# A change to a kernel

A Trainium2 kernel in Tile. Each change is traced through the code before it is run; then its result is given, and at the end why.

## The inputs

From the reference program:

~~~python
D_MODEL = 2048
BATCH = 1
SEQ = 256
DEPTH = 1
HEAD_DIM = 128
NORM_EPS = 1e-6
SB_HEADS = 8
SB_WIDTH = SB_HEADS * HEAD_DIM
SB_BLOCK = 128
CONV_WIDTH = 1024
CONV_KERNEL = 31
SGU_WIDTH = 1024
SGU_GROUPS = 8
SGU_CHUNK = 128
DIL_PATTERNS = ((128, 1), (512, 4), (2048, 16))
DIL_NGROUPS = 3
DIL_SLOTS = 8
DIL_WIDTH = DIL_SLOTS * HEAD_DIM
DIL_BLOCK = 128
N_BRANCH = 4
BRANCH_WIDTH = 1024
IN_SIZES = (SB_WIDTH, SB_WIDTH, SB_WIDTH, SB_WIDTH,
            CONV_WIDTH, CONV_WIDTH, CONV_WIDTH,
            SGU_WIDTH, SGU_WIDTH, SGU_WIDTH,
            DIL_NGROUPS * DIL_WIDTH, DIL_NGROUPS * DIL_WIDTH,
            DIL_WIDTH, DIL_WIDTH)
IN_WIDTH = 18432
kernel_name = "hybrid_sb_conv_sgu_dilated_block"
_first_inputs = setup_inputs
_narrow_inputs = setup_inputs
~~~

The reference program's inputs, by name, type and shape:

~~~text
x: float32 [1, 256, 2048]
norm_g: float32 [1, 2048]
w_in: float32 [1, 2048, 18432]
conv_w: float32 [1, 31, 1024]
conv_b: float32 [1, 1024]
conv_ln_g: float32 [1, 1024]
conv_ln_b: float32 [1, 1024]
sgu_ln_g: float32 [1, 1024]
sgu_ln_b: float32 [1, 1024]
sgu_w: float32 [1, 8, 128, 128]
sgu_b: float32 [1, 8, 128]
w_branch: float32 [1, 4, 1024, 2048]
w_gate: float32 [1, 2048, 8192]
b_gate: float32 [1, 8192]
w_out: float32 [1, 2048, 2048]
final_g: float32 [2048]
~~~

## The kernel

This version passes the check below. Parts that the changes do not touch are left out, as marked.

~~~python
from contextlib import ExitStack
import numpy as np
import concourse.bass as bass
import concourse.tile as tile
from concourse import mybir
from concourse._compat import with_exitstack
F32 = mybir.dt.float32
F32R = mybir.dt.float32r
AF = mybir.ActivationFunctionType
ALU = mybir.AluOpType
AX = mybir.AxisListType
P = 128
S = 256
D = 2048
KD = D // P
BW = 1024
KB = BW // P
NH = 8
TAPS = 31
EPS = 1e-6
SCALE = 128 ** -0.5
NEG = -1.0e30
SPLIT_AHEAD = 100
CONV_BEHIND = 100
OFF = dict(a_q=0, a_k=1024, a_v=2048, a_g=3072, b_a=4096, b_b=5120, b_g=6144,
           c_u=7168, c_v=8192, c_g=9216, d_q=10240, d_k=13312, d_v=16384, d_g=17408)
BRANCH = dict(a=0, b=1, c=2, d=3)
def weight_plan():
    plan = []
    for n in ("b_a", "b_b", "b_g", "a_q", "a_k", "a_g", "c_u", "c_g", "d_g", "d_q", "d_k"):
        plan += [("in", OFF[n] // P + i) for i in range(24 if n in ("d_q", "d_k") else 8)]
    for n in ("d_v", "a_v", "c_v"):
        plan += [("inN", OFF[n] // 512 + c, q) for c in range(2) for q in range(4)]
    plan += [("gateN", g, q) for g in range(16) for q in range(4)]
    plan += [("brN", b, c, q) for b in range(4) for c in range(4) for q in range(2)]
    plan += [("out", c, q) for c in range(4) for q in range(4)]
    return plan
C_ID, C_ONE, C_SEL, C_NEGM, C_TRI = 0, 128, 256, 272, 656
C_K = 272
C_N = 784
V_NG, V_CW, V_CB, V_LG, V_LB = 0, 16, 264, 272, 280
V_N = 288
@with_exitstack
def hybrid_block(ctx: ExitStack, tc, w, x, xT, vec, bg, cst, dmask, sgu_wT, sgu_lg, sgu_lb, sgu_b, final_g, out):
    nc = tc.nc
    V, A, T = nc.vector, nc.scalar, nc.tensor
    cp = ctx.enter_context(tc.tile_pool(name="cst", bufs=1))
    big = ctx.enter_context(tc.tile_pool(name="big", bufs=1))
    s_p = ctx.enter_context(tc.tile_pool(name="s", bufs=4))
    ph_p = ctx.enter_context(tc.tile_pool(name="ph", bufs=2))
    v_p = ctx.enter_context(tc.tile_pool(name="v", bufs=1))
    st_p = ctx.enter_context(tc.tile_pool(name="st", bufs=6))
    hi_p = ctx.enter_context(tc.tile_pool(name="hi", bufs=3))
    lo_p = ctx.enter_context(tc.tile_pool(name="lo", bufs=2))
    ev_p = ctx.enter_context(tc.tile_pool(name="ev", bufs=2))
    qk_p = ctx.enter_context(tc.tile_pool(name="qk", bufs=4))
    so_p = ctx.enter_context(tc.tile_pool(name="so", bufs=5))
    sm_p = ctx.enter_context(tc.tile_pool(name="sm", bufs=2))
    dr_p = ctx.enter_context(tc.tile_pool(name="dr", bufs=1, space=bass.MemoryType.DRAM))
    ps_x = ctx.enter_context(tc.tile_pool(name="psx", bufs=1, space=bass.MemoryType.PSUM))
    ps_n = ctx.enter_context(tc.tile_pool(name="psn", bufs=2, space=bass.MemoryType.PSUM))
    ps_t = ctx.enter_context(tc.tile_pool(name="pst", bufs=3, space=bass.MemoryType.PSUM))
    ps_s = ctx.enter_context(tc.tile_pool(name="pss", bufs=2, space=bass.MemoryType.PSUM))
    ctx.enter_context(tc.manual_schedule(engines={mybir.EngineType.PE}))
    index = {e: n for n, e in enumerate(weight_plan())}
    used = set()
    def load_weights(expect, pieces=1, between=None, again=False):
        assert again == (expect in used), expect
        used.add(expect)
        st = st_p.tile([P, 2048], F32, tag="st", name="st")
        n = 2048 // pieces
        for c in range(pieces):
            nc.sync.dma_start(st[:, c * n:(c + 1) * n], w[index[expect]][:, c * n:(c + 1) * n])
            if between is not None:
                between(c)
        return st
    def split(hi, lo, src):
        A.activation(hi, src, AF.Copy)
        V.tensor_sub(lo, src, hi.bitcast(F32))
    def new_hi():
        return hi_p.tile([P, 2048], F32R, tag="hi", name="hi")[:]
    def new_lo():
        return lo_p.tile([P, 2048], F32R, tag="lo", name="lo")[:]
    def split_tile(st):
        hi, lo = new_hi(), new_lo()
        with tc.high_priority(SPLIT_AHEAD):
            split(hi, lo, st[:])
        return hi, lo
    def next_weights(expect):
        return split_tile(load_weights(expect))
    pending = []
    def later(n, fn):
        pending.append([n, fn])
    def tick():
        due = []
        for e in list(pending):
            e[0] -= 1
            if e[0] <= 0:
                pending.remove(e)
                due.append(e[1])
        for fn in due:
            with tc.high_priority(SPLIT_AHEAD):
                fn()
    vec_sb = cp.tile([P, V_N], F32, name="vec_sb")
    nc.scalar.dma_start(vec_sb[:, 0:V_CW], vec[:, 0:V_CW])
    cst_sb = cp.tile([P, C_K], F32, name="cst_sb")
    warm = sm_p.tile([P, 2], F32, tag="rc", bufs=1, name="warm")
    nc.gpsimd.memset(warm[:], 1.0)
    A.activation(warm[:], warm[:], AF.Copy)
    ident = cst_sb[:, C_ID:C_ID + P]
    ones = cst_sb[:, C_ONE:C_ONE + P]
    def phase(name, dtype=F32):
        return ph_p.tile([P, 2048], dtype, tag="ph", name=name)
    def rsqrt(dst, src, n, shape):
        w = shape[1]
        sc = ev_p.tile([P, 2, w], F32, tag="rs" if w == S else f"rs{w}", bufs=1, name="rs")
        vp, sq = sc[:, 0, :], sc[:, 1, :]
        V.tensor_scalar(vp, src, 1.0 / n, EPS, op0=ALU.mult, op1=ALU.add)
        A.activation(sq, vp, AF.Sqrt)
        V.reciprocal(dst, sq)
        if shape[1] == 1:
            V.scalar_tensor_tensor(sq, dst, vp, dst, op0=ALU.mult, op1=ALU.mult)
        else:
            V.tensor_mul(sq, dst, dst)
            V.tensor_mul(sq, sq, vp)
        V.tensor_scalar(sq, sq, -0.5, 1.5, op0=ALU.mult, op1=ALU.add)
        V.tensor_mul(dst, dst, sq)
    xt = [phase(f"xt{i}")[:].rearrange("p (k t) -> p k t", k=KB) for i in range(2)]
    xuh = [s_p.tile([P, KB, S], F32R, tag="s", name=f"xuh{i}") for i in range(2)]
    xul = [s_p.tile([P, KB, S], F32R, tag="s", name=f"xul{i}") for i in range(2)]
    xhl = big.tile([P, KD, 2 * S], F32R, tag="xhl", name="xhl")
    rstd = sm_p.tile([P, S], F32, tag="mean", bufs=1, name="rstd")
    rstd_n = cp.tile([P, 2], F32, name="rstd_n")
    def load_x(k, n):
        nc.sync.dma_start(xt[k // 8][:, k % 8:k % 8 + n, :], xT[:, k:k + n, :])
    def norm_g(k):
        return vec_sb[:, V_NG + k:V_NG + k + 1]
    def split_x(k):
        h, l = xuh[k // 8][:, k % 8, :], xul[k // 8][:, k % 8, :]
        A.activation(h, xt[k // 8][:, k % 8, :], AF.Copy, scale=norm_g(k))
        V.scalar_tensor_tensor(l, xt[k // 8][:, k % 8, :], norm_g(k), h.bitcast(F32), op0=ALU.mult, op1=ALU.subtract)
    def make_h():
        nc.sync.dma_start(cst_sb[:], cst[:, 0:C_K])
        red, rd2 = (so_p.tile([P, 2, S], F32, tag="so", name=n) for n in ("red", "rd2"))
        for q in range(4):
            part = st_p.tile([P, 4, S], F32, tag="st", name="xsq")[:]
            A.activation(part, xt[q // 2][:, 4 * (q % 2):4 * (q % 2) + 4, :], AF.Square)
            V.tensor_reduce((red if q < 2 else rd2)[:, q % 2, :], part.rearrange("p k t -> p t k"), axis=AX.X, op=ALU.add)
        V.tensor_add(red[:], red[:], rd2[:])
        pst = ps_s.tile([P, 512], F32, tag="s", name="pst")
        psn = ps_s.tile([P, 512], F32, tag="s", name="psn")
        T.matmul(pst[:, :S], ones, red[:, 0, :], start=True, stop=False)
        T.matmul(pst[:, :S], ones, red[:, 1, :], start=False, stop=True)
        rsqrt(rstd[:], pst[:, :S], float(D), [P, S])
        for q in range(4):
            for k in range(4 * q, 4 * q + 4):
                xk = xt[k // 8][:, k % 8, :]
                V.scalar_tensor_tensor(xk, xk, norm_g(k), rstd[:], op0=ALU.mult, op1=ALU.mult)
            ks = slice(4 * q, 4 * q + 4)
            split(xhl[:, ks, 0:S], xhl[:, ks, S:2 * S], xt[q // 2][:, 4 * (q % 2):4 * (q % 2) + 4, :])
        for b in range(2):
            T.matmul(psn[:, b:b + 1], rstd[0:1, b * P:(b + 1) * P], ones[0:1, 0:1], start=True, stop=True)
        V.tensor_copy(rstd_n[:], psn[:, 0:2])
    def mm_t(ps, weights, rhs):
        hi, lo = weights
        for k in range(KD):
            o = k * P
            def full(start, stop):
                T.matmul(ps[:], hi[:, o:o + P], rhs[:, k, :], start=start, stop=stop)
            def half():
                T.matmul(ps[:, 0:S], lo[:, o:o + P], rhs[:, k, 0:S], start=False, stop=False)
            if k < KD - 1:
                full(k == 0, False)
                half()
            else:
                half()
                full(False, True)
    def ft(name, i):
        return ("in", OFF[name] // P + i)
    def proj_t(e0, e1, funcs=(None, None), n=0):
        dst = qk_p.tile([P, 2, S], F32, tag="qk", name="dst")
        for j, e in enumerate((e0, e1)):
            ps = ps_t.tile([P, 512], F32, tag="t", name="ps")
            mm_t(ps, next_weights(e), xhl)
            with tc.high_priority(SPLIT_AHEAD):
                bt = ev_p.tile([P, S], F32, tag="bt", name="bt")
                A.activation(bt[:], ps[:, S:2 * S], AF.Copy)
                V.tensor_add(dst[:, j, :], ps[:, 0:S], bt[:])
                if funcs[j] is not None:
                    A.activation(dst[:, j, :], dst[:, j, :], funcs[j])
            step((n + 1) // 2 if j == 0 else n // 2)
        tick()
        return dst
    def mm_n(ps, weights, k0, lh, first, last, tbs=(0, 1)):
        hi, lo = weights
        for kk in range(4):
            o = kk * 512
            for tb in tbs:
                st = first and kk == 0
                sp = last and kk == 3
                T.matmul(ps[tb][:], lh(k0 + kk, 0, tb), hi[:, o:o + 512], start=st, stop=False)
                T.matmul(ps[tb][:], lh(k0 + kk, 0, tb), lo[:, o:o + 512], start=False, stop=False)
                T.matmul(ps[tb][:], lh(k0 + kk, 1, tb), hi[:, o:o + 512], start=False, stop=sp)
    def n_banks(i, name):
        pool, tag = ((ps_n, "n"), (ps_t, "t"))[i % 2]
        return [pool.tile([P, 512], F32, tag=tag, name=name) for _ in range(2)]
    def xu_lh(k, part, tb):
        return (xul if part else xuh)[k // 8][:, k % 8, tb * P:(tb + 1) * P]
    def first_weights(q, expect):
        if q == 0:
            st = load_weights(expect, 4, lambda c: load_x(2 * c, 2) if c < 2 else None)
        elif q == 1:
            st = load_weights(expect, 2, lambda c: load_x(4 + 4 * c, 4))
        else:
            st = load_weights(expect, 1, lambda c: load_x(12, 4) if q == 2 else None)
        n = 512 if q == 0 else 1024
        hi, lo = new_hi(), new_lo()
        for o in range(0, 2048, n):
            for k in range(n // 512):
                split_x(4 * q + o // 512 + k)
            split(hi[:, o:o + n], lo[:, o:o + n], st[:, o:o + n])
        return hi, lo
    sx = {}
    def make_sx():
        def quarter(k0, t0, name):
            q = st_p.tile([P, KB, P], F32, tag="st", name=name)
            V.tensor_add(q[:], xhl[:, k0:k0 + KB, t0:t0 + P].bitcast(F32), xhl[:, k0:k0 + KB, S + t0:S + t0 + P].bitcast(F32))
            return q
        def put(name, src):
            t = s_p.tile([P, 2, KB, P], F32R, tag="s", name=name)
            split(t[:, 0], t[:, 1], src)
            sx[name] = t
# ... lines 233 to 244 left out
    def x_part(name):
        if name in ("a11", "a12", "a22"):
            k0, t0 = (0 if name == "a11" else KB), (P if name == "a22" else 0)
            return lambda k, part: xhl[:, k0 + k, part * S + t0:part * S + t0 + P]
        return lambda k, part: sx[name][:, part, k, :]
    def group(expect, sink, bias=None):
        def tile_of(c, h, j):
            e = expect(c, 2 * h + j)
            return load_weights(e, again=e in used)
        def half(ps, st, name, j, first, last):
            lh = x_part(name)
            hi, lo = split_tile(st)
            for kk in range(4):
                k, o = 4 * j + kk, kk * 512
                for i, (part, w_) in enumerate(((0, hi), (0, lo), (1, hi))):
                    T.matmul(ps[:], lh(k, part), w_[:, o:o + 512], start=first and j == kk == i == 0,
                             stop=last and j == 1 and kk == 3 and i == 2, skip_group_check=name not in ("a11", "s1", "a12"))
        def add_to(st, other):
            with tc.high_priority(SPLIT_AHEAD):
                V.tensor_add(st[:], st[:], other[:])
        def keep(ps, name):
            t = so_p.tile([P, 512], F32, tag="so", name=name)
            with tc.high_priority(SPLIT_AHEAD):
                A.activation(t[:], ps[:], AF.Copy)
            return t
        def done(tb, c, op, a, b, t):
            with tc.high_priority(SPLIT_AHEAD):
                if op is not None:
                    op(t[:], a[:], b[:])
                sink(tb, c, t, op is not None)
        X = ps_x.tile([P, 512], F32, tag="x", name="X")
# ... lines 276 to 283 left out
        Z = ps_n.tile([P, 512], F32, tag="n", name="Z")
# ... lines 285 to 307 left out
        Y = ps_n.tile([P, 512], F32, tag="n", name="Y")
# ... lines 309 to 319 left out
    queue = []
    def step(n=1):
        while n > 0 and queue:
            try:
                next(queue[0])
                n -= 1
            except StopIteration:
                queue.pop(0)
    g_dr = dr_p.tile([4, 2, P, D], F32, name="g_dr")
    y_dr = {b: dr_p.tile([P, KB, S], F32, name=f"y_dr_{b}") for b in BRANCH}
    m_dr = dr_p.tile([2, P, D], F32, name="m_dr")
    bgr = cp.tile([P, 512], F32R, name="bgr")
    sel = cp.tile([P, 16], F32R, name="sel")
    def gate_bias():
        b0 = so_p.tile([P, 512], F32, tag="so", name="b0")
        b1 = so_p.tile([P, 512], F32, tag="so", name="b1")
        nc.gpsimd.dma_start(b0[:], bg[0])
        nc.gpsimd.dma_start(b1[:], bg[1])
        V.tensor_add(b0[:], b0[:], b1[:])
        A.activation(sel[:], cst_sb[:, C_SEL:C_SEL + 16], AF.Copy)
        A.activation(bgr[:], b0[:], AF.Copy)
        V.tensor_sub(bgr[32:64, :], b0[32:64, :], bgr[32:64, :].bitcast(F32))
    def gate_group(b, cc):
        bi = BRANCH[b]
        def sink(tb, c, t, in_sbuf):
            g = t if in_sbuf else so_p.tile([P, 512], F32, tag="so", name="g")
            A.activation(g[:], t[:], AF.Sigmoid)
            o = (2 * cc + c) * 512
            nc.gpsimd.dma_start(g_dr[bi, tb, :, o:o + 512], g[:])
        return group(lambda c, q: ("gateN", bi * 4 + 2 * cc + c, q), sink, bias=bi * 2 + cc)
    def v_group(name, func):
        def sink(tb, c, t, in_sbuf):
            if name not in vs:
                vs[name] = new_v(name)
            A.activation(vs[name][:, tb, c * 512:(c + 1) * 512], t[:], func)
        return group(lambda c, q: ("inN", OFF[name] // 512 + c, q), sink)
    vs = {}
    def new_v(name):
        return v_p.tile([P, 2, BW], F32, tag="v", name=name)
    def put_y(b, h, n, src):
        nc.gpsimd.dma_start(y_dr[b][:, h:h + n, :], src)
    def branch(b, first=False, sink=None, n=0):
        bi = BRANCH[b]
        yf = st_p.tile([P, 2048], F32, tag="st", name="yf")
        nc.sync.dma_start(yf[:], y_dr[b][:].rearrange("p k t -> p (k t)"))
        yhl = [phase(n, F32R) for n in ("yh", "yl")]
        with tc.high_priority(SPLIT_AHEAD):
            split(yhl[0][:], yhl[1][:], yf[:])
        def y_lh(k, part, tb):
            o = k * S + tb * P
            return yhl[part][:, o:o + P]
        for c in range(4):
            psy = n_banks(1 if queue else c, "psy")
            for q in range(2):
                mm_n(psy, next_weights(("brN", bi, c, q)), 4 * q, y_lh, q == 0, q == 1)
                step(n)
            tick()
            o = c * 512
            for tb in range(2):
                g = so_p.tile([P, 512], F32, tag="so", name="gl")
                nc.gpsimd.dma_start(g[:], g_dr[bi, tb, :, o:o + 512])
                V.tensor_mul(g[:], psy[tb][:], g[:])
                if not first:
                    m = so_p.tile([P, 512], F32, tag="so", name="ml")
                    nc.gpsimd.dma_start(m[:], m_dr[tb, :, o:o + 512])
                    V.tensor_add(g[:], g[:], m[:])
                if sink is None:
                    nc.gpsimd.dma_start(m_dr[tb, :, o:o + 512], g[:])
                else:
                    sink(c, tb, g)
    vd = new_v("vd")
    for c in range(2):
        ps = n_banks(c, "psv")
        for q in range(4):
            e = ("inN", OFF["d_v"] // 512 + c, q)
            mm_n(ps, next_weights(e) if c else first_weights(q, e), 4 * q, xu_lh, q == 0, q == 3)
        if c == 0:
            make_h()
        for tb in range(2):
            A.activation(vd[:, tb, c * 512:(c + 1) * 512], ps[tb][:], AF.Copy, scale=rstd_n[:, tb:tb + 1])
    nc.gpsimd.dma_start(vec_sb[:, V_CW:], vec[:, V_CW:])
    gate_bias()
    glu = s_p.tile([P, KB, S], F32, tag="s", name="glu")
    cv = s_p.tile([P, KB, S], F32, tag="s", name="cv")
    taps = [(i, lag) for i in range(8) for lag in range(TAPS)]
    def conv(n):
        for _ in range(min(n, len(taps))):
            i, lag = taps.pop(0)
            t = V_CW + i * TAPS + TAPS - 1 - lag
            wc = vec_sb[:, t:t + 1]
            dst, src = cv[:, i, lag:S], glu[:, i, 0:S - lag]
            with tc.high_priority(-CONV_BEHIND):
                if lag == 0:
                    V.tensor_scalar(dst, src, wc, vec_sb[:, V_CB + i:V_CB + i + 1], op0=ALU.mult, op1=ALU.add)
                else:
                    V.scalar_tensor_tensor(dst, src, wc, dst, op0=ALU.mult, op1=ALU.add)
    for i in range(8):
        ab = proj_t(ft("b_a", i), ft("b_b", i), (None, AF.Sigmoid))
        V.tensor_mul(glu[:, i, :], ab[:, 0, :], ab[:, 1, :])
        conv(8)
    ph = [phase(f"ph_d{i}")[:] for i in range(2)]
    dmv, e0, pT = ph[0][:, 0:1152], ph[0][:, 1152:1536].rearrange("p (g t) -> p g t", g=3), ph[0][:, 1536:1920]
    e1 = ph[1][:, 0:768].rearrange("p (g t) -> p g t", g=3)
    nc.gpsimd.dma_start(dmv, dmask)
    def d_head(h, sg, n):
        sm = sm_p.tile([P, 16], F32, tag="sm", name="sm")
        def scores(g, qk, qs):
            s = ps_s.tile([P, 512], F32, tag="s", name="s")
            T.matmul(s[:, 0:P], qk[:, 0, 0:P], qk[:, 1, 0:P], start=True, stop=True)
            hi, lo = qs
            T.matmul(s[:, P:P + S], hi[:, 0, P:S], hi[:, 1, :], start=True, stop=False)
            T.matmul(s[:, P:P + S], hi[:, 0, P:S], lo[:, 1, :], start=False, stop=False)
            T.matmul(s[:, P:P + S], lo[:, 0, P:S], hi[:, 1, :], start=False, stop=True)
            V.tensor_tensor_reduce(e0[:, g, :], s[:, 0:P], dmv[:, g * P:(g + 1) * P], 1.0, -3.0e38,
                                   op0=ALU.add, op1=ALU.max, accum_out=sm[:, g:g + 1])
            V.tensor_tensor_reduce(e1[:, g, :], s[:, P:P + S], dmv[:, 384 + g * S:384 + (g + 1) * S], 1.0, -3.0e38,
                                   op0=ALU.add, op1=ALU.max, accum_out=sm[:, 3 + g:4 + g])
            if g == 2:
                softmax()
        def softmax():
            V.tensor_reduce(sm[:, 6:8], sm[:, 0:6].rearrange("p (b g) -> p b g", b=2), axis=AX.X, op=ALU.max)
            V.tensor_scalar(sm[:, 8:10], sm[:, 6:8], -SCALE, None, op0=ALU.mult)
            for b, e in enumerate((e0, e1)):
                A.activation(e, e, AF.Exp, bias=sm[:, 8 + b:9 + b], scale=SCALE, accum_out=sm[:, 10 + b:11 + b])
            V.reciprocal(sm[:, 12:14], sm[:, 10:12])
            for b, e in enumerate((e0, e1)):
                V.tensor_add(e[:, 0, :], e[:, 0, :], e[:, 1, :])
                V.tensor_add(e[:, 0, :], e[:, 0, :], e[:, 2, :])
                V.tensor_scalar(e[:, 0, :], e[:, 0, :], sm[:, 12 + b:13 + b], None, op0=ALU.mult)
            later(1, transpose)
        def transpose():
            pp = ps_s.tile([P, 512], F32, tag="s", name="pp")
            T.transpose(pp[:, 0:P], e0[:, 0, :], ident)
            T.transpose(pp[:, P:2 * P], e1[:, 0, 0:P], ident)
            T.transpose(pp[:, 2 * P:3 * P], e1[:, 0, P:S], ident)
            A.activation(pT, pp[:, 0:384], AF.Copy)
            later(1, values)
        def values():
            o = ps_s.tile([P, 512], F32, tag="s", name="o")
            T.matmul(o[:, 0:S], vd[:, 0, h * P:(h + 1) * P], pT[:, 0:S], start=True, stop=False)
            T.matmul(o[:, P:S], vd[:, 1, h * P:(h + 1) * P], pT[:, S:384], start=False, stop=True)
            V.tensor_mul(sg[:, h % 2, :], o[:, 0:S], sg[:, h % 2, :])
            if h % 2:
                put_y("d", h - 1, 2, sg[:])
        for g in range(3):
            qk = proj_t(ft("d_q", 8 * g + h), ft("d_k", 8 * g + h), n=n)
            conv(8)
            qs = [qk_p.tile([P, 2, S], F32R, tag=n, bufs=1, name=n) for n in ("qh", "ql")]
            with tc.high_priority(SPLIT_AHEAD):
                split(qs[0][:], qs[1][:], qk[:])
            later(1, lambda g=g, qk=qk, qs=qs: scores(g, qk, qs))
    def bc8(ap):
        return ap.unsqueeze(1).to_broadcast([P, KB, S])
    def chan_red(src):
        red = ev_p.tile([P, S], F32, tag="bt", name="red")
        V.tensor_reduce(red[:], src.rearrange("p c t -> p t c"), axis=AX.X, op=ALU.add)
        return red
    def chan_sum(red):
        ps = ps_s.tile([P, 512], F32, tag="s", name="pcs")
        T.matmul(ps[:, 0:S], ones, red[:], start=True, stop=True)
        return ps
    def conv_norm():
        red = chan_red(cv[:])
        later(1, lambda: conv_norm2(red))
    def conv_norm2(red):
        pm = chan_sum(red)
        mean = sm_p.tile([P, S], F32, tag="mean", bufs=1, name="mean")
        A.activation(mean[:], pm[:, 0:S], AF.Copy, scale=1.0 / BW)
        V.tensor_sub(cv[:], cv[:], bc8(mean[:]))
        csq = s_p.tile([P, KB, S], F32, tag="s", name="csq")
        A.activation(csq[:], cv[:], AF.Square)
        red = chan_red(csq[:])
        later(1, lambda: conv_norm3(red))
    def conv_norm3(red):
        pv = chan_sum(red)
        rs = sm_p.tile([P, S], F32, tag="mean", bufs=1, name="rs")
        rsqrt(rs[:], pv[:, 0:S], float(BW), [P, S])
        V.tensor_mul(cv[:], cv[:], bc8(rs[:]))
        for i in range(8):
            A.activation(cv[:, i, :], cv[:, i, :], AF.Silu, bias=vec_sb[:, V_LB + i:V_LB + i + 1],
                         scale=vec_sb[:, V_LG + i:V_LG + i + 1])
        put_y("b", 0, KB, cv[:])
        make_sx()
    for h0 in range(0, NH, 2):
        sg = proj_t(ft("d_g", h0), ft("d_g", h0 + 1), (AF.Silu, AF.Silu))
        conv(8)
        if h0 == 6:
            conv(len(taps))
            conv_norm()
            queue += [gate_group("d", 0), gate_group("d", 1), v_group("a_v", AF.Copy)]
        d_head(h0, sg, 0)
        d_head(h0 + 1, sg, 6 if h0 == 6 else 0)
    for i in range(0, 8, 2):
        bg = proj_t(ft("b_g", i), ft("b_g", i + 1), (AF.Silu, AF.Silu), n=6)
        cn = qk_p.tile([P, 2, S], F32, tag="qk", name="cn")
        nc.gpsimd.dma_start(cn[:], y_dr["b"][:, i:i + 2, :])
        V.tensor_mul(bg[:], bg[:], cn[:])
        put_y("b", i, 2, bg[:])
    while queue:
        step()
    queue += [gate_group(b, cc) for b in "ba" for cc in range(2)]
    branch("d", first=True, n=1)
    va = vs["a_v"]
    ph, pr = phase("ph_a")[:], phase("pr_a", F32R)[:]
    negm, tri = ph[:, 0:384], ph[:, 384:512]
    zm, sp = (ph[:, 512 + 768 * i:1280 + 768 * i].rearrange("p (j t) -> p j t", j=2) for i in range(2))
    sph, spl = (pr[:, 256 + 768 * i:1024 + 768 * i].rearrange("p (j t) -> p j t", j=2) for i in range(2))
    tri_r, ones_r = pr[:, 0:P], pr[:, P:2 * P]
    nc.gpsimd.dma_start(ph[:, 0:512], cst[:, C_NEGM:C_NEGM + 512])
    A.activation(tri_r, tri, AF.Copy)
    A.activation(ones_r, ones, AF.Copy)
    def a_pair(h0):
        sg = proj_t(ft("a_g", h0), ft("a_g", h0 + 1), (AF.Silu, AF.Silu), n=4)
        def scores(j, qk):
            z = ps_s.tile([P, 512], F32, tag="s", name="z")
            T.matmul(z[:, 0:S], qk[:, 1, 0:P], qk[:, 0, :], start=True, stop=True)
            T.matmul(z[:, S:384], qk[:, 1, P:S], qk[:, 0, P:S], start=True, stop=True)
            V.scalar_tensor_tensor(zm[:, j, :], z[:, 0:384], SCALE, negm, op0=ALU.mult, op1=ALU.add)
            if j:
                A.activation(sp, zm, AF.Abs)
                A.activation(sp, sp, AF.Exp, scale=-1.0)
                A.activation(sp, sp, AF.Ln, bias=1.0)
                V.scalar_tensor_tensor(sp, zm, 0.0, sp, op0=ALU.max, op1=ALU.add)
                split(sph, spl, sp)
                later(1, sums)
        def sums():
            for j in range(2):
                c = ps_s.tile([P, 512], F32, tag="s", name="cc")
                T.matmul(c[:, 0:384], tri_r, sph[:, j, :], start=True, stop=False)
                T.matmul(c[:, P:S], ones_r, sph[:, j, S:384], start=False, stop=False)
                T.matmul(c[:, P:S], ones_r, spl[:, j, S:384], start=False, stop=False)
                T.matmul(c[:, 0:384], tri_r, spl[:, j, :], start=False, stop=True)
                V.tensor_sub(zm[:, j, :], zm[:, j, :], c[:, 0:384])
            A.activation(zm, zm, AF.Exp)
            later(1, values)
        def values():
            o = ps_s.tile([P, 512], F32, tag="s", name="o")
            for j in range(2):
                h = h0 + j
                T.matmul(o[:, j * S:(j + 1) * S], va[:, 0, h * P:(h + 1) * P], zm[:, j, 0:S],
                         start=True, stop=False)
                T.matmul(o[:, j * S + P:(j + 1) * S], va[:, 1, h * P:(h + 1) * P], zm[:, j, S:384],
                         start=False, stop=True)
            V.tensor_mul(sg[:], o[:].rearrange("p (j t) -> p j t", j=2), sg[:])
            put_y("a", h0, 2, sg[:])
        for j in range(2):
            qk = proj_t(ft("a_q", h0 + j), ft("a_k", h0 + j), n=4)
            later(1, lambda j=j, qk=qk: scores(j, qk))
    for h0 in range(0, NH, 2):
        a_pair(h0)
    while queue:
        step()
        tick()
    while pending:
        tick()
    queue += [v_group("c_v", AF.Gelu_apprx_tanh), gate_group("c", 0), gate_group("c", 1)]
    branch("b", n=1)
    branch("a", n=1)
    swb = phase("swb")[:].rearrange("p (a h t) -> p a h t", a=2, h=NH)
    lgb = phase("lgb")[:].rearrange("p (a c) -> p a c", a=2)
    nc.gpsimd.dma_start(swb[:, 0], sgu_wT)
    nc.gpsimd.dma_start(swb[:, 1], sgu_b.unsqueeze(0).to_broadcast([P, NH, P]))
    nc.gpsimd.dma_start(lgb[:, 0], sgu_lg.to_broadcast([P, BW]))
    nc.gpsimd.dma_start(lgb[:, 1], sgu_lb.to_broadcast([P, BW]))
    nc.gpsimd.affine_select(swb[:, 0], swb[:, 0], pattern=[[0, NH], [1, P]], compare_op=ALU.is_ge, fill=0.0,
                            base=0, channel_multiplier=-1)
    vc = vs["c_v"]
    mv = sm_p.tile([P, 2, 2], F32, tag="mv", bufs=1, name="mv")
    bst = sm_p.tile([P, 2, 2, 6], F32, tag="bst", bufs=1, name="bst")
    rc = sm_p.tile([P, 2], F32, tag="rc", bufs=1, name="rc")
    for tb in range(2):
        for c in range(2):
            V.bn_stats(bst[:, tb, c, :], vc[:, tb, c * 512:(c + 1) * 512])
        V.bn_aggr(mv[:, tb, :], bst[:, tb, :, :])
    rsqrt(rc[:], mv[:, :, 1], 1.0, [P, 2])
    for tb in range(2):
        V.tensor_scalar(vc[:, tb, :], vc[:, tb, :], mv[:, tb, 0:1], rc[:, tb:tb + 1],
                        op0=ALU.subtract, op1=ALU.mult)
        V.tensor_mul(vc[:, tb, :], vc[:, tb, :], lgb[:, 0, :])
        V.tensor_add(vc[:, tb, :], vc[:, tb, :], lgb[:, 1, :])
    def c_mix(i, ug):
        pz = ps_s.tile([P, 512], F32, tag="s", name="pz")
        for tb in range(2):
            T.matmul(pz[:, tb * P:(tb + 1) * P], vc[:, tb, i * P:(i + 1) * P], swb[:, 0, i, :], start=True, stop=True)
        zt = ev_p.tile([P, 2, P], F32, tag="bt", name="zt")
        V.tensor_add(zt[:], pz[:, 0:S].rearrange("p (b t) -> p b t", b=2),
                     swb[:, 1, i, :].unsqueeze(1).to_broadcast([P, 2, P]))
        V.tensor_mul(ug[:, 0, :], ug[:, 0, :], zt[:].rearrange("p b t -> p (b t)"))
        V.tensor_mul(ug[:, 0, :], ug[:, 0, :], ug[:, 1, :])
        put_y("c", i, 1, ug[:, 0:1, :])
    for i in range(8):
        ug = proj_t(ft("c_u", i), ft("c_g", i), (AF.Gelu_apprx_tanh, AF.Silu), n=3 if i < 6 else 4)
        later(2 if i < 6 else 1, lambda i=i, ug=ug: c_mix(i, ug))
    while queue:
        step()
        tick()
    while pending:
        tick()
    mh = [s_p.tile([P, KB, S], F32R, tag="s", name=f"mh{i}") for i in range(2)]
    ml = [s_p.tile([P, KB, S], F32R, tag="s", name=f"ml{i}") for i in range(2)]
    held = {}
    def turn(c):
        for f0 in (0, 2):
            pt = ps_t.tile([P, 512], F32, tag="t", name="pt")
            for f in range(2):
                for tb in range(2):
                    o = f * S + tb * P
                    T.transpose(pt[:, o:o + P], held[c, tb][:, (f0 + f) * P:(f0 + f + 1) * P], ident)
            ks = slice(4 * (c % 2) + f0, 4 * (c % 2) + f0 + 2)
            src = pt[:].rearrange("p (f t) -> p f t", f=2)
            A.activation(mh[c // 2][:, ks, :], src, AF.Copy)
            V.tensor_sub(ml[c // 2][:, ks, :], src, mh[c // 2][:, ks, :].bitcast(F32))
    def sink_c(c, tb, g):
        held[c, tb] = g
        if tb and c:
            turn(c - 1)
    branch("c", sink=sink_c)
    fg = v_p.tile([P, D], F32, tag="v", name="fg")
    nc.gpsimd.dma_start(fg[:], final_g.to_broadcast([P, D]))
    r = [phase(f"r{i}") for i in range(2)]
    ss = sm_p.tile([P, 2, 4], F32, tag="ss", bufs=1, name="ss")
    def m_lh(k, part, tb):
        return (ml if part else mh)[k // 8][:, k % 8, tb * P:(tb + 1) * P]
    sq1 = sm_p.tile([P, 2], F32, tag="rc", bufs=1, name="sq1")
    A.activation(sq1[:], ones[:, 0:2], AF.Sqrt)
    wh = big.tile([P, 4, 2048], F32R, tag="xhl", name="wh")
    def finish(c, ps, tb):
        cs = slice(c * 512, (c + 1) * 512)
        xr = qk_p.tile([P, 512], F32, tag="qk", name="xr")
        nc.gpsimd.dma_start(xr[:], x[tb * P:(tb + 1) * P, cs])
        V.tensor_add(xr[:], ps[tb][:], xr[:])
        sq = ev_p.tile([P, 512], F32, tag="rs", bufs=1, name="sq")
        A.activation(sq[:], xr[:], AF.Square, accum_out=ss[:, tb, c:c + 1])
        V.tensor_mul(r[tb][:, cs], xr[:], fg[:, cs])
    def store(tb):
        sr = sm_p.tile([P, 1], F32, tag="sr", bufs=2, name="sr")
        V.tensor_reduce(sr[:], ss[:, tb, :], axis=AX.X, op=ALU.add)
        rf = sm_p.tile([P, 1], F32, tag="rf", bufs=2, name="rf")
        rsqrt(rf[:], sr[:], float(D), [P, 1])
        for c in range(4):
            cs = slice(c * 512, (c + 1) * 512)
            if c == 3:
                A.activation(r[tb][:, cs], r[tb][:, cs], AF.Copy, scale=rf[:])
            else:
                V.tensor_scalar(r[tb][:, cs], r[tb][:, cs], rf[:], None, op0=ALU.mult)
            (nc.scalar if c % 2 else nc.sync).dma_start(out[tb * P:(tb + 1) * P, cs], r[tb][:, cs])
    for c in range(3):
        ps = n_banks(c, "pso")
# ... lines 668 to 671 left out
        for tb in range(2):
# ... lines 673 to 675 left out
        st = load_weights(("out", 3, q))
        lo = new_lo() if q < 2 else new_hi()
# ... lines 678 to 680 left out
    ps = n_banks(1, "pso")
    for tb in range(2):
# ... lines 683 to 703 left out
    def col(a, n):
        return np.asarray(a).reshape(n, P).T
# ... lines 706 to 730 left out
def kernel(**inputs):
# ... lines 732 to 735 left out
    for name, a in _layouts(inputs).items():
        a = np.ascontiguousarray(a)
        arrays[f"in_{name}_dram"] = a
        args.append(nc.dram_tensor(f"in_{name}_dram", a.shape, mybir.dt.from_np(a.dtype), kind="ExternalInput").ap())
    args.append(nc.dram_tensor("out_0_dram", (S, D), F32, kind="ExternalOutput").ap())
# ... lines 741 to 745 left out
~~~

## The check

Each version is built for the chip and then run in the instruction-level simulator with its race detector on. The run must end, and the outputs must be finite and agree with the reference within bounds. A version can fail by a data race, a semaphore race, a deadlock, NaN or inf, wrong values, a read of memory that it has not written, or a refusal by the build. The simulator fills memory that was never written with NaN and refuses most reads of bytes that still belong to an earlier tile. Tile gives a tile its slot at its first write; tiles of one tag take their slots in the order in which the code first writes them, while other ready work may be reordered; a deadlock over slots is found when the kernel is built.

## Change 1, to the kernel above

~~~diff
--- before.py
+++ after.py
@@ -21,6 +21,7 @@
 SCALE = 128 ** -0.5
 NEG = -1.0e30
 SPLIT_AHEAD = 100
+CHAIN_AHEAD = 600
 CONV_BEHIND = 100
 OFF = dict(a_q=0, a_k=1024, a_v=2048, a_g=3072, b_a=4096, b_b=5120, b_g=6144,
            c_u=7168, c_v=8192, c_g=9216, d_q=10240, d_k=13312, d_v=16384, d_g=17408)
@@ -51,7 +52,7 @@
     v_p = ctx.enter_context(tc.tile_pool(name="v", bufs=1))
     st_p = ctx.enter_context(tc.tile_pool(name="st", bufs=6))
     hi_p = ctx.enter_context(tc.tile_pool(name="hi", bufs=3))
-    lo_p = ctx.enter_context(tc.tile_pool(name="lo", bufs=2))
+    lo_p = ctx.enter_context(tc.tile_pool(name="lo", bufs=3))
     ev_p = ctx.enter_context(tc.tile_pool(name="ev", bufs=2))
     qk_p = ctx.enter_context(tc.tile_pool(name="qk", bufs=4))
     so_p = ctx.enter_context(tc.tile_pool(name="so", bufs=5))
@@ -99,7 +100,7 @@
                 pending.remove(e)
                 due.append(e[1])
         for fn in due:
-            with tc.high_priority(SPLIT_AHEAD):
+            with tc.high_priority(CHAIN_AHEAD):
                 fn()
     vec_sb = cp.tile([P, V_N], F32, name="vec_sb")
     nc.scalar.dma_start(vec_sb[:, 0:V_CW], vec[:, 0:V_CW])
@@ -113,7 +114,8 @@
         return ph_p.tile([P, 2048], dtype, tag="ph", name=name)
     def rsqrt(dst, src, n, shape):
         w = shape[1]
-        sc = ev_p.tile([P, 2, w], F32, tag="rs" if w == S else f"rs{w}", bufs=1, name="rs")
+        sc = (so_p.tile([P, 2, w], F32, tag="so", name="rs") if w == S else
+              ev_p.tile([P, 2, w], F32, tag=f"rs{w}", bufs=1, name="rs"))
         vp, sq = sc[:, 0, :], sc[:, 1, :]
         V.tensor_scalar(vp, src, 1.0 / n, EPS, op0=ALU.mult, op1=ALU.add)
         A.activation(sq, vp, AF.Sqrt)
@@ -145,10 +147,11 @@
         for q in range(4):
             part = st_p.tile([P, 4, S], F32, tag="st", name="xsq")[:]
             A.activation(part, xt[q // 2][:, 4 * (q % 2):4 * (q % 2) + 4, :], AF.Square)
-            V.tensor_reduce((red if q < 2 else rd2)[:, q % 2, :], part.rearrange("p k t -> p t k"), axis=AX.X, op=ALU.add)
+            V.tensor_reduce((red if q < 2 else rd2)[:, q % 2, :], part.rearrange("p k t -> p t k"),
+                            axis=AX.X, op=ALU.add)
         V.tensor_add(red[:], red[:], rd2[:])
+        yield
         pst = ps_s.tile([P, 512], F32, tag="s", name="pst")
-        psn = ps_s.tile([P, 512], F32, tag="s", name="psn")
         T.matmul(pst[:, :S], ones, red[:, 0, :], start=True, stop=False)
         T.matmul(pst[:, :S], ones, red[:, 1, :], start=False, stop=True)
         rsqrt(rstd[:], pst[:, :S], float(D), [P, S])
@@ -158,9 +161,12 @@
                 V.scalar_tensor_tensor(xk, xk, norm_g(k), rstd[:], op0=ALU.mult, op1=ALU.mult)
             ks = slice(4 * q, 4 * q + 4)
             split(xhl[:, ks, 0:S], xhl[:, ks, S:2 * S], xt[q // 2][:, 4 * (q % 2):4 * (q % 2) + 4, :])
+        yield
+        psn = ps_s.tile([P, 512], F32, tag="s", name="psn")
         for b in range(2):
             T.matmul(psn[:, b:b + 1], rstd[0:1, b * P:(b + 1) * P], ones[0:1, 0:1], start=True, stop=True)
         V.tensor_copy(rstd_n[:], psn[:, 0:2])
+        yield
     def mm_t(ps, weights, rhs):
         hi, lo = weights
         for k in range(KD):
@@ -349,22 +355,26 @@
         return group(lambda c, q: ("gateN", bi * 4 + 2 * cc + c, q), sink, bias=bi * 2 + cc)
     def v_group(name, func):
         def sink(tb, c, t, in_sbuf):
-            if name not in vs:
-                vs[name] = new_v(name)
-            A.activation(vs[name][:, tb, c * 512:(c + 1) * 512], t[:], func)
+            g = t if in_sbuf else so_p.tile([P, 512], F32, tag="so", name="g")
+            if func is not None or not in_sbuf:
+                A.activation(g[:], t[:], func or AF.Copy)
+            nc.gpsimd.dma_start(v_dr[name][:, tb, c * 512:(c + 1) * 512], g[:])
         return group(lambda c, q: ("inN", OFF[name] // 512 + c, q), sink)
-    vs = {}
-    def new_v(name):
-        return v_p.tile([P, 2, BW], F32, tag="v", name=name)
+    v_dr = {n: dr_p.tile([P, 2, BW], F32, name=f"v_dr_{n}") for n in ("d_v", "a_v", "c_v")}
+    def load_v(name, h0):
+        v = v_p.tile([P, 2, 2 * P], F32, tag="v", name="v")
+        nc.gpsimd.dma_start(v[:], v_dr[name][:, :, h0 * P:(h0 + 2) * P])
+        return v
     def put_y(b, h, n, src):
         nc.gpsimd.dma_start(y_dr[b][:, h:h + n, :], src)
-    def branch(b, first=False, sink=None, n=0):
+    def branch(b, first=False, sink=None, n=0, ahead=3):
         bi = BRANCH[b]
         yf = st_p.tile([P, 2048], F32, tag="st", name="yf")
         nc.sync.dma_start(yf[:], y_dr[b][:].rearrange("p k t -> p (k t)"))
         yhl = [phase(n, F32R) for n in ("yh", "yl")]
         with tc.high_priority(SPLIT_AHEAD):
             split(yhl[0][:], yhl[1][:], yf[:])
+        step(ahead)
         def y_lh(k, part, tb):
             o = k * S + tb * P
             return yhl[part][:, o:o + P]
@@ -387,16 +397,20 @@
                     nc.gpsimd.dma_start(m_dr[tb, :, o:o + 512], g[:])
                 else:
                     sink(c, tb, g)
-    vd = new_v("vd")
+    psv = [n_banks(c, "psv") for c in range(2)]
+    for q in range(4):
+        mm_n(psv[0], first_weights(q, ("inN", OFF["d_v"] // 512, q)), 4 * q, xu_lh, q == 0, q == 3)
+    parts = make_h()
+    next(parts)
+    for q in range(4):
+        mm_n(psv[1], next_weights(("inN", OFF["d_v"] // 512 + 1, q)), 4 * q, xu_lh, q == 0, q == 3)
+        if q in (0, 2):
+            next(parts)
     for c in range(2):
-        ps = n_banks(c, "psv")
-        for q in range(4):
-            e = ("inN", OFF["d_v"] // 512 + c, q)
-            mm_n(ps, next_weights(e) if c else first_weights(q, e), 4 * q, xu_lh, q == 0, q == 3)
-        if c == 0:
-            make_h()
         for tb in range(2):
-            A.activation(vd[:, tb, c * 512:(c + 1) * 512], ps[tb][:], AF.Copy, scale=rstd_n[:, tb:tb + 1])
+            t = so_p.tile([P, 512], F32, tag="so", name="vd")
+            A.activation(t[:], psv[c][tb][:], AF.Copy, scale=rstd_n[:, tb:tb + 1])
+            nc.gpsimd.dma_start(v_dr["d_v"][:, tb, c * 512:(c + 1) * 512], t[:])
     nc.gpsimd.dma_start(vec_sb[:, V_CW:], vec[:, V_CW:])
     gate_bias()
     glu = s_p.tile([P, KB, S], F32, tag="s", name="glu")
@@ -418,18 +432,18 @@
         V.tensor_mul(glu[:, i, :], ab[:, 0, :], ab[:, 1, :])
         conv(8)
     ph = [phase(f"ph_d{i}")[:] for i in range(2)]
-    dmv, e0, pT = ph[0][:, 0:1152], ph[0][:, 1152:1536].rearrange("p (g t) -> p g t", g=3), ph[0][:, 1536:1920]
-    e1 = ph[1][:, 0:768].rearrange("p (g t) -> p g t", g=3)
+    dmv, pT = ph[0][:, 0:1152], ph[0][:, 1152:1536]
+    es = [(ph[0][:, 1536:1920], ph[1][:, 0:768]), (ph[1][:, 768:1152], ph[1][:, 1152:1920])]
+    es = [[e.rearrange("p (g t) -> p g t", g=3) for e in pair] for pair in es]
     nc.gpsimd.dma_start(dmv, dmask)
-    def d_head(h, sg, n):
+    def d_head(h, sg, vd, n):
+        h2 = h % 2
+        e0, e1 = es[h2]
         sm = sm_p.tile([P, 16], F32, tag="sm", name="sm")
-        def scores(g, qk, qs):
+        def scores(g, qk):
             s = ps_s.tile([P, 512], F32, tag="s", name="s")
             T.matmul(s[:, 0:P], qk[:, 0, 0:P], qk[:, 1, 0:P], start=True, stop=True)
-            hi, lo = qs
-            T.matmul(s[:, P:P + S], hi[:, 0, P:S], hi[:, 1, :], start=True, stop=False)
-            T.matmul(s[:, P:P + S], hi[:, 0, P:S], lo[:, 1, :], start=False, stop=False)
-            T.matmul(s[:, P:P + S], lo[:, 0, P:S], hi[:, 1, :], start=False, stop=True)
+            T.matmul(s[:, P:P + S], qk[:, 0, P:S], qk[:, 1, :], start=True, stop=True)
             V.tensor_tensor_reduce(e0[:, g, :], s[:, 0:P], dmv[:, g * P:(g + 1) * P], 1.0, -3.0e38,
                                    op0=ALU.add, op1=ALU.max, accum_out=sm[:, g:g + 1])
             V.tensor_tensor_reduce(e1[:, g, :], s[:, P:P + S], dmv[:, 384 + g * S:384 + (g + 1) * S], 1.0, -3.0e38,
@@ -446,7 +460,7 @@
                 V.tensor_add(e[:, 0, :], e[:, 0, :], e[:, 1, :])
                 V.tensor_add(e[:, 0, :], e[:, 0, :], e[:, 2, :])
                 V.tensor_scalar(e[:, 0, :], e[:, 0, :], sm[:, 12 + b:13 + b], None, op0=ALU.mult)
-            later(1, transpose)
+            later(2, transpose)
         def transpose():
             pp = ps_s.tile([P, 512], F32, tag="s", name="pp")
             T.transpose(pp[:, 0:P], e0[:, 0, :], ident)
@@ -456,18 +470,15 @@
             later(1, values)
         def values():
             o = ps_s.tile([P, 512], F32, tag="s", name="o")
-            T.matmul(o[:, 0:S], vd[:, 0, h * P:(h + 1) * P], pT[:, 0:S], start=True, stop=False)
-            T.matmul(o[:, P:S], vd[:, 1, h * P:(h + 1) * P], pT[:, S:384], start=False, stop=True)
+            T.matmul(o[:, 0:S], vd[:, 0, h2 * P:(h2 + 1) * P], pT[:, 0:S], start=True, stop=False)
+            T.matmul(o[:, P:S], vd[:, 1, h2 * P:(h2 + 1) * P], pT[:, S:384], start=False, stop=True)
             V.tensor_mul(sg[:, h % 2, :], o[:, 0:S], sg[:, h % 2, :])
             if h % 2:
                 put_y("d", h - 1, 2, sg[:])
         for g in range(3):
             qk = proj_t(ft("d_q", 8 * g + h), ft("d_k", 8 * g + h), n=n)
             conv(8)
-            qs = [qk_p.tile([P, 2, S], F32R, tag=n, bufs=1, name=n) for n in ("qh", "ql")]
-            with tc.high_priority(SPLIT_AHEAD):
-                split(qs[0][:], qs[1][:], qk[:])
-            later(1, lambda g=g, qk=qk, qs=qs: scores(g, qk, qs))
+            later(1, lambda g=g, qk=qk: scores(g, qk))
     def bc8(ap):
         return ap.unsqueeze(1).to_broadcast([P, KB, S])
     def chan_red(src):
@@ -507,19 +518,19 @@
             conv(len(taps))
             conv_norm()
             queue += [gate_group("d", 0), gate_group("d", 1), v_group("a_v", AF.Copy)]
-        d_head(h0, sg, 0)
-        d_head(h0 + 1, sg, 6 if h0 == 6 else 0)
+        vd = load_v("d_v", h0)
+        d_head(h0, sg, vd, 0)
+        d_head(h0 + 1, sg, vd, 6 if h0 == 6 else 0)
     for i in range(0, 8, 2):
         bg = proj_t(ft("b_g", i), ft("b_g", i + 1), (AF.Silu, AF.Silu), n=6)
         cn = qk_p.tile([P, 2, S], F32, tag="qk", name="cn")
         nc.gpsimd.dma_start(cn[:], y_dr["b"][:, i:i + 2, :])
         V.tensor_mul(bg[:], bg[:], cn[:])
         put_y("b", i, 2, bg[:])
-    while queue:
+    while len(queue) > 1:
         step()
     queue += [gate_group(b, cc) for b in "ba" for cc in range(2)]
     branch("d", first=True, n=1)
-    va = vs["a_v"]
     ph, pr = phase("ph_a")[:], phase("pr_a", F32R)[:]
     negm, tri = ph[:, 0:384], ph[:, 384:512]
     zm, sp = (ph[:, 512 + 768 * i:1280 + 768 * i].rearrange("p (j t) -> p j t", j=2) for i in range(2))
@@ -529,7 +540,8 @@
     A.activation(tri_r, tri, AF.Copy)
     A.activation(ones_r, ones, AF.Copy)
     def a_pair(h0):
-        sg = proj_t(ft("a_g", h0), ft("a_g", h0 + 1), (AF.Silu, AF.Silu), n=4)
+        sg = proj_t(ft("a_g", h0), ft("a_g", h0 + 1), (AF.Silu, AF.Silu), n=3)
+        va = load_v("a_v", h0)
         def scores(j, qk):
             z = ps_s.tile([P, 512], F32, tag="s", name="z")
             T.matmul(z[:, 0:S], qk[:, 1, 0:P], qk[:, 0, :], start=True, stop=True)
@@ -555,7 +567,7 @@
         def values():
             o = ps_s.tile([P, 512], F32, tag="s", name="o")
             for j in range(2):
-                h = h0 + j
+                h = j
                 T.matmul(o[:, j * S:(j + 1) * S], va[:, 0, h * P:(h + 1) * P], zm[:, j, 0:S],
                          start=True, stop=False)
                 T.matmul(o[:, j * S + P:(j + 1) * S], va[:, 1, h * P:(h + 1) * P], zm[:, j, S:384],
@@ -563,15 +575,15 @@
             V.tensor_mul(sg[:], o[:].rearrange("p (j t) -> p j t", j=2), sg[:])
             put_y("a", h0, 2, sg[:])
         for j in range(2):
-            qk = proj_t(ft("a_q", h0 + j), ft("a_k", h0 + j), n=4)
+            qk = proj_t(ft("a_q", h0 + j), ft("a_k", h0 + j), n=3)
             later(1, lambda j=j, qk=qk: scores(j, qk))
     for h0 in range(0, NH, 2):
         a_pair(h0)
+    while pending:
+        step(3)
+        tick()
     while queue:
         step()
-        tick()
-    while pending:
-        tick()
     queue += [v_group("c_v", AF.Gelu_apprx_tanh), gate_group("c", 0), gate_group("c", 1)]
     branch("b", n=1)
     branch("a", n=1)
@@ -583,7 +595,8 @@
     nc.gpsimd.dma_start(lgb[:, 1], sgu_lb.to_broadcast([P, BW]))
     nc.gpsimd.affine_select(swb[:, 0], swb[:, 0], pattern=[[0, NH], [1, P]], compare_op=ALU.is_ge, fill=0.0,
                             base=0, channel_multiplier=-1)
-    vc = vs["c_v"]
+    vc = st_p.tile([P, 2, BW], F32, tag="st", name="vc")
+    nc.gpsimd.dma_start(vc[:], v_dr["c_v"][:])
     mv = sm_p.tile([P, 2, 2], F32, tag="mv", bufs=1, name="mv")
     bst = sm_p.tile([P, 2, 2, 6], F32, tag="bst", bufs=1, name="bst")
     rc = sm_p.tile([P, 2], F32, tag="rc", bufs=1, name="rc")
@@ -597,10 +610,12 @@
                         op0=ALU.subtract, op1=ALU.mult)
         V.tensor_mul(vc[:, tb, :], vc[:, tb, :], lgb[:, 0, :])
         V.tensor_add(vc[:, tb, :], vc[:, tb, :], lgb[:, 1, :])
-    def c_mix(i, ug):
+    nc.gpsimd.dma_start(v_dr["c_v"][:], vc[:])
+    def c_mix(i, ug, vc):
+        i2 = i % 2
         pz = ps_s.tile([P, 512], F32, tag="s", name="pz")
         for tb in range(2):
-            T.matmul(pz[:, tb * P:(tb + 1) * P], vc[:, tb, i * P:(i + 1) * P], swb[:, 0, i, :], start=True, stop=True)
+            T.matmul(pz[:, tb * P:(tb + 1) * P], vc[:, tb, i2 * P:(i2 + 1) * P], swb[:, 0, i, :], start=True, stop=True)
         zt = ev_p.tile([P, 2, P], F32, tag="bt", name="zt")
         V.tensor_add(zt[:], pz[:, 0:S].rearrange("p (b t) -> p b t", b=2),
                      swb[:, 1, i, :].unsqueeze(1).to_broadcast([P, 2, P]))
@@ -608,12 +623,12 @@
         V.tensor_mul(ug[:, 0, :], ug[:, 0, :], ug[:, 1, :])
         put_y("c", i, 1, ug[:, 0:1, :])
     for i in range(8):
-        ug = proj_t(ft("c_u", i), ft("c_g", i), (AF.Gelu_apprx_tanh, AF.Silu), n=3 if i < 6 else 4)
-        later(2 if i < 6 else 1, lambda i=i, ug=ug: c_mix(i, ug))
-    while queue:
-        step()
-        tick()
+        ug = proj_t(ft("c_u", i), ft("c_g", i), (AF.Gelu_apprx_tanh, AF.Silu), n=1 if i < 4 else 2)
+        if i % 2 == 0:
+            vc = load_v("c_v", i)
+        later(2, lambda i=i, ug=ug, vc=vc: c_mix(i, ug, vc))
     while pending:
+        step(2)
         tick()
     mh = [s_p.tile([P, KB, S], F32R, tag="s", name=f"mh{i}") for i in range(2)]
     ml = [s_p.tile([P, KB, S], F32R, tag="s", name=f"ml{i}") for i in range(2)]
@@ -633,8 +648,8 @@
         held[c, tb] = g
         if tb and c:
             turn(c - 1)
-    branch("c", sink=sink_c)
-    fg = v_p.tile([P, D], F32, tag="v", name="fg")
+    branch("c", sink=sink_c, ahead=20)
+    fg = st_p.tile([P, D], F32, tag="st", name="fg")
     nc.gpsimd.dma_start(fg[:], final_g.to_broadcast([P, D]))
     r = [phase(f"r{i}") for i in range(2)]
     ss = sm_p.tile([P, 2, 4], F32, tag="ss", bufs=1, name="ss")
@@ -648,7 +663,7 @@
         xr = qk_p.tile([P, 512], F32, tag="qk", name="xr")
         nc.gpsimd.dma_start(xr[:], x[tb * P:(tb + 1) * P, cs])
         V.tensor_add(xr[:], ps[tb][:], xr[:])
-        sq = ev_p.tile([P, 512], F32, tag="rs", bufs=1, name="sq")
+        sq = so_p.tile([P, 512], F32, tag="so", name="sq")
         A.activation(sq[:], xr[:], AF.Square, accum_out=ss[:, tb, c:c + 1])
         V.tensor_mul(r[tb][:, cs], xr[:], fg[:, cs])
     def store(tb):
~~~

### Trace

1. Hunks in order.
- `CHAIN_AHEAD = 600`: priority of work run by `tick`.
- `lo_p` bufs 2 to 3 (tag `lo`, 8 KiB each).
- `rsqrt` scratch for w == 256 moves from tag `rs` to tag `so`.
- `make_h` becomes a generator with three yields; `psn` is created later.
- `v_group` stores through `v_dr`; `load_v` brings back head pairs in tag `v` (bufs 1).
- `branch` gets `step(ahead)`.
- Startup interleaves `psv[1]` with `make_h`; `vd` goes to DRAM through `so` tiles.
- `d_head`: double `es`, single `pT`, plain fp32 scores, no `qh`/`ql`, transpose one tick later.
- `while len(queue) > 1`; step counts for a and c; drain loops changed.
- `vc` normalised in an `st` tile, written back, reloaded in pairs; `fg` in `st`; `sq` in `so`.

2. Space. `lo` adds 8 KiB. Tag `v` falls from 8 KiB to 2*256*4 = 2 KiB, since `fg`, its other large user, has left. `qh` and `ql` free 4 KiB and `rs` 2 KiB. The net is -4 KiB. `rs` [P,2,256] and `sq` [P,512] are 2 KiB, exactly a `so` tile.

3. Startup. `psv[0]` takes both `psn` banks and `psv[1]` two of three `pst` banks. Does `psv[1]`'s accumulation, open across the `make_h` matmuls, lose its bits? `pst` and `psn` are `ps_s` tiles in other banks, and the Trainium skill's PSUM page confines a first matmul's clear to its own 2 KiB bank. The first `next(parts)` loads `cst_sb` and forms `red`; the second (after q=0) forms `rstd` and `xhl`; the third (after q=2) writes `rstd_n`. All of it precedes `scale=rstd_n[:, tb:tb + 1]` and the first `proj_t`. Nothing is left behind the last yield. `red`, `rd2`, `rs` take three of five `so` slots.

4. How many steps does a group take? The yields are partly left out. The old counts fit 14: three groups got 3*6 + 4*6 = 42 steps, four groups got 8 + 12*4 = 56. The new ones agree: 3 + 8 + 12*3 = 47, plus three draining ticks at 3, is 56. This is inference, so the key reads are also checked against the drain lines.

5. Is `v_dr["a_v"]` fully written before `load_v("a_v", 0)`? `while len(queue) > 1` ends with both d gates popped, so `g_dr` for d is complete. After 42 steps the a_v group has had all 14. Any tail runs in `branch`, which gives 3 + 8 = 11 further steps, and the first `proj_t` 3 more before `load_v`. The a_v writes thus precede the read on this count. For b and a gates, `while queue: step()` still drains everything.

6. Is c_v ready? Branches b and a give 11 + 11 = 22 steps; c_v is first and needs 14, so `nc.gpsimd.dma_start(vc[:], v_dr["c_v"][:])` comes after. Remaining: 42 - 22 = 20; projections give 4*1 + 4*2 = 12, two draining ticks give 4, leaving 4. `step(ahead)` with 20 clears them before `g_dr` of c is read, and the queue is popped, so `n_banks(1 if queue else c)` alternates safely. The write-back and reload of c_v are DRAM-tile accesses that Tile orders, like `y_dr`.

7. Tag `v`, one slot: does a load wait for ever? Head 1's last scores run at the tick of the next `sg` projection; `later(2, transpose)` puts the transpose at head 2's g=1 and values at its g=2. `load_v("d_v", 2)` stands before these, so its write waits for head 1's values. The new tile is first read by head 2's values: scores g=2 at head 3's g=0, then transpose, values at the `sg` projection that follows g=2. PE work between never needs the new tile, so no cycle arises. The gpsimd load, not yet ready, need not be placed before other ready work. In a: old values run at the j=1 tick after the new load; new values come in the next pair. In c: `c_mix(1)` runs at projection 3's tick, after load 2 is traced; `c_mix(2)` at projection 4's. Same shape, no cycle. The closures carry their own `vd`, `va`, `vc`.

8. Tag `qk`, four slots, with values a tick later. During head 2's g=2: old `sg`, new `sg`, qk of g=1, new dst: four. At g=1: both `sg`, qk of g=0, dst: four. PE runs scores of g=0 before the g=2 projection, so that slot frees. In the `b_g` loop: old `sg`, bg, cn, plus transients that need no later PE work. No wait closes on itself.

9. Is head 7 finished before branch d? Ticks at i=0 scores, i=2 count down, i=4 transpose, i=6 values and `put_y("d", 6, 2, ...)`. The fourth tick lies inside the last `proj_t`, before `branch("d", ...)` reads `y_dr`. Done in time, with no tick to spare.

10. Layout. ph[0]: dmv 0:1152, pT 1152:1536, e0 1536:1920. ph[1]: e1 0:768, odd e0 768:1152, odd e1 1152:1920. Disjoint, below 2048. Head 2 writes the even pair after head 0's transpose was traced; head 1's transpose rewrites pT three ticks after head 0's. Tile orders these.

11. Scores. `qk[:, 0, P:S]` is 128 columns, `qk[:, 1, :]` 256, output 256 columns in one bank. The second start clears the bits of a completed group only, and data stay. Plain fp32 is at least as exact as the two-part product. In values, `h2` and `h = j` index the 256-wide pair; stores still use h0. Right elements.

12. Tag `so`, five slots. Could kept group tiles plus `gl` and `ml` fill it? c_v's kept tiles already coexisted with these in branch b and a at steps 2 to 14; the new stopping points are 5, 7, 9, 11. The sink's extra tile goes out through DMA, as with gates. Group's body is partly left out, so this stays a small risk. In branch c, held tiles 3 + `gl` + `ml` = 5 is as printed, with the queue empty. `rs` of `conv_norm3` comes at head 6, before queue steps start. `sq` needs one slot after branch c.

13. Tag `st`, six slots. `vc`'s first write waits only for earlier c_v stores; `fg` keeps one slot to the end, leaving five for output weights that are split at once. `lo` only gains a slot.

14. `CHAIN_AHEAD` only changes choice among ready ACT and VectorE work; PE stays in code order, and data dependencies are tracked. First writes within a tag keep code order.

15. Operands: DMAs use SBUF or DRAM; PSUM is read only by ScalarE and VectorE. GpSimd touches no PSUM.

16. Weighing: no fault found. The riskiest new access is `load_v("a_v", 0)` on DRAM that a partly unseen generator writes; `step(ahead)` with `n=1` in branch d closes it at 14 steps a group. Next is `so` pressure. The forecast is a pass.

Verdict before the run: it passes the check (chance of passing: 83 in 100).

### Result

The version passed the check. It also gave the right result on a Trainium2 chip.

## Why change 1 passed

A near version produced NaN or inf:

~~~text
NonfiniteError: dt.float32@xr_10725_set:[[512, 128], [1, 512]]_acted has 65024 nonfinite elements, 99.21875%
~~~

From that version to this one:

~~~diff
--- before.py
+++ after.py
@@ -433,9 +433,11 @@
         conv(8)
     ph = [phase(f"ph_d{i}")[:] for i in range(2)]
-    dmv, e0, pT = ph[0][:, 0:1152], ph[0][:, 1152:1536].rearrange("p (g t) -> p g t", g=3), ph[0][:, 1536:1920]
-    e1 = ph[1][:, 0:768].rearrange("p (g t) -> p g t", g=3)
+    dmv, pT = ph[0][:, 0:1152], ph[0][:, 1152:1536]
+    es = [(ph[0][:, 1536:1920], ph[1][:, 0:768]), (ph[1][:, 768:1152], ph[1][:, 1152:1920])]
+    es = [[e.rearrange("p (g t) -> p g t", g=3) for e in pair] for pair in es]
     nc.gpsimd.dma_start(dmv, dmask)
     def d_head(h, sg, vd, n):
         h2 = h % 2
+        e0, e1 = es[h2]
         sm = sm_p.tile([P, 16], F32, tag="sm", name="sm")
         def scores(g, qk):
~~~

The risk is `later(2, transpose)`. Head 0's softmax runs at the tick of head 1's g=0. At the g=1 tick `transpose` only counts down, while head 1's `scores` for g=0 runs and writes `e0[:, 0, :]` and `e1[:, 0, :]`. Head 0's `transpose` reads those slices a tick later, at g=2. Here `e0, e1 = es[h2]` gives head 1 another pair; the even pair is rewritten only in head 2, after that read. In the kernel before change 1, `later(1, transpose)` put the transpose first at the g=1 tick, since it was appended before that `scores`.

The near version lacks only these pair lines. One pair served all heads, so even heads transposed the next head's raw masked scores. Tile ordered the accesses as the code was traced, so no race arose; the data was the wrong head's. Odd heads escaped: the extra `sg` tick let the transpose come first.

The message fits, likely: mask entries (values not printed; `NEG = -1.0e30` would fit) reach `xr`, whose `AF.Square` overflows fp32. 65024 is 127 × 512, which fits one row of 128 staying finite, likely one with no masked key. The deciding rule comes from the code: tick order against buffer reuse.

The trace in hindsight. Step 10 decided it: "Head 2 writes the even pair after head 0's transpose was traced" is right, as is its three-tick gap for `pT`. It did not say that a single pair would fail under `later(2, transpose)`, and step 16 named `load_v("a_v", 0)` as the riskiest access instead.

Two false steps. The first is in 13, "`vc`'s first write waits only for earlier c_v stores"; it also needs a free `st` slot, one of six. The second is in 14, "`CHAIN_AHEAD` only changes choice among ready ACT and VectorE work": the functions that `tick` runs also issue gpsimd DMAs through `put_y`, and these get the priority too. Both conclusions stand.

Steps 4, 5, 6 and 12 rest on the left-out body of `group`; the 14 steps are a guess. The pass settles that those reads find written data and that the `so`, `qk` and `v` slots do not deadlock in this build.

To carry over. When a change delays a deferred reader by a tick, replay the ticks for two successive users of its buffer and check that the next user's first write comes after the delayed read. Ordered accesses alone do not make the data the right one.
